# A change to a kernel

A Trainium2 kernel in Tile for eight cores. Each change is traced through the code before it is run; then its result is given, and at the end why.

## The inputs

From the reference program:

~~~python
D_MODEL = 1024
BATCH = 1
SEQ = 1024
DEPTH = 1
GRID_W = 64
CTX_LEN = 256
D_MIX = D_MODEL
D_SSM = D_MIX // 2
SSM_HEADDIM = 64
SSM_HEADS = D_SSM // SSM_HEADDIM
SSM_STATE = 128
SSM_GROUPS = 2
SSM_CONV = 5
SSD_CHUNK = 128
XBC_DIM = D_SSM + 2 * SSM_GROUPS * SSM_STATE
D_CONV = D_MIX - D_SSM
CONV_WIDTH = 31
IN_COLS = D_SSM + XBC_DIM + 2 * SSM_HEADS + 2 * D_CONV
PEER_HEADS = 8
PEER_KEY_DIM = 256
N_KEYS = 128
N_EXPERTS = N_KEYS * N_KEYS
PEER_TOPK = 16
PEER_BLOCK = 128
EPS = 1e-6
kernel_name = "hymba_ssd_conformer_peer_dit_layer"
_first_inputs = setup_float32
~~~

The reference program's inputs, by name, type and shape, before any split over the cores:

~~~text
x: bfloat16 [1, 1024, 1024]
c: bfloat16 [1, 1024]
ctx: bfloat16 [1, 256, 1024]
c_ctx: bfloat16 [1024]
ada_w: bfloat16 [1, 1024, 6144]
ada_b: bfloat16 [1, 6144]
norm1_w: bfloat16 [1, 1024]
norm2_w: bfloat16 [1, 1024]
w_in: bfloat16 [1, 1024, 2576]
ssm_conv_w: bfloat16 [1, 5, 1024]
ssm_conv_b: bfloat16 [1, 1024]
ssm_dt_bias: bfloat16 [1, 2, 8]
ssm_a_log: bfloat16 [1, 2, 8]
ssm_d: bfloat16 [1, 8]
ssm_norm_w: bfloat16 [1, 512]
cfm_conv_w: bfloat16 [1, 31, 512]
cfm_conv_b: bfloat16 [1, 512]
cfm_ln_w: bfloat16 [1, 512]
cfm_ln_b: bfloat16 [1, 512]
w_out: bfloat16 [1, 1024, 1024]
peer_wq: bfloat16 [1, 1024, 2048]
peer_subkeys: bfloat16 [1, 8, 2, 128, 128]
peer_u: bfloat16 [1, 16384, 1024]
peer_v: bfloat16 [1, 16384, 1024]
final_norm_w: bfloat16 [1024]
~~~

## The kernel

This version passes the check below. Parts that the changes do not touch are left out, as marked.

~~~python
import numpy as np
import ml_dtypes
import concourse.bass as bass
import concourse.tile as tile
from concourse import mybir
BF = mybir.dt.bfloat16
F32 = mybir.dt.float32
I32 = mybir.dt.int32
AF = mybir.ActivationFunctionType
OP = mybir.AluOpType
AX = mybir.AxisListType
RG = [list(range(8))]
CAND = [16 // (a + 1) for a in range(8)]
NC = 50
def input_shard_spec():
    ax = ("core_a", "core_b", "hbm")
    return {
        "ada_w": (None, None, ax),
        "ada_b": (None, ax),
        "peer_u": (None, ax, None),
        "peer_v": (None, ax, None),
    }
def _tables():
    i = np.arange(128)
    f = np.zeros((128, 5, 128), np.float32)
# ... lines 26 to 36 left out
    for r in range(8):
# ... lines 38 to 42 left out
        for c in range(8):
            for k in range(8):
                m[0, c, k] = c < k < r
                m[1, c, k] = r < k < c
            bias[0, c] = 0.0 if c < r else -30000.0
            bias[1, c] = 0.0 if c > r else -30000.0
        for k in range(8):
            m[0, 8, k] = k < r
            m[1, 8, k] = k > r
        row[2:146] = m.reshape(-1)
        row[146:164] = bias.reshape(-1)
        core[r] = row[None]
    pos = np.zeros((128, NC), np.int32)
    off = 0
    for a in range(8):
# ... lines 58 to 63 left out
    ints = np.zeros((128, 180), np.int32)
    ints[:, 0:128] = i[None, :]
    ints[:, 128:128 + NC] = pos
    return f, b.astype(ml_dtypes.bfloat16), core, ints
def kernel(tc, ins, outs):
    nc = tc.nc
    V, S, G, PE, SP = nc.vector, nc.scalar, nc.gpsimd, nc.tensor, nc.sync
    out = outs[0]
    tf, tb, tcore, tint = _tables()
    d_f = nc.inline_tensor(tf, name="tab_f")
    d_b = nc.inline_tensor(tb, name="tab_b")
    d_c = nc.inline_tensor(tcore, name="tab_core")
    d_i = nc.inline_tensor(tint, name="tab_i")
    pid = SP.partition_id()
    from contextlib import ExitStack
    es, mx = ExitStack(), ExitStack()
    with es:
        C = es.enter_context(tc.sbuf_pool(name="const", bufs=1))
        PS = es.enter_context(tc.psum_pool(name="ps", bufs=8))
        P = es.enter_context(tc.sbuf_pool(name="persist", bufs=1))
        def bank(shape, dtype=F32, name="bank"):
            return PS.tile(shape, dtype, name=name, tag="b")
        def mm(o, l, r, start, stop):
            PE.matmul(o, l, r, start=start, stop=stop)
        uid = [0]
        def rsqrt(ss, n, rows, scale, eps):
            uid[0] += 1
            u = uid[0]
            v = W.tile([128, n], F32, name=f"rv{u}", tag=f"rv{n}")
            y = W.tile([128, n], F32, name=f"ry{u}", tag=f"ry{n}")
            t = W.tile([128, n], F32, name=f"rt{u}", tag=f"rt{n}")
            r = rows
            V.tensor_scalar(v[r], ss, scale, eps, OP.mult, OP.add)
            V.tensor_scalar(t[r].bitcast(I32), v[r].bitcast(I32), 1, None, OP.logical_shift_right)
            V.tensor_scalar(y[r].bitcast(I32), t[r].bitcast(I32), -1.0, float(0x5F3759DF), OP.mult, OP.add)
            for _ in range(3):
                V.tensor_tensor(t[r], y[r], y[r], OP.mult)
                V.scalar_tensor_tensor(t[r], t[r], -0.5, v[r], OP.mult, OP.mult)
                V.scalar_tensor_tensor(y[r], t[r], 1.5, y[r], OP.add, OP.mult)
            return y
        cf = C.tile([128, 5, 128], F32, name="cf")
        cb = C.tile([128, 4, 128], BF, name="cb")
        ci = C.tile([128, 180], I32, name="ci")
        cc = C.tile([128, 168], F32, name="cc")
        ident, iota_b, mskF, mskB = cb[:, 0, :], cb[:, 1, :], cb[:, 2, :], cb[:, 3, :]
        triF, triB, sGT, sLT, ones32 = (cf[:, q, :] for q in range(5))
        xt = P.tile([128, 1024], BF, name="xt")
        skT = P.tile([128, 16, 128], BF, name="skT")
        xo = P.tile([128, 1024], F32, name="xo")
        g2b = P.tile([128, 1024], F32, name="g2b")
        fwb = P.tile([128, 1024], BF, name="fwb")
        h2T = P.tile([128, 8, 128], BF, name="h2T")
        M = mx.enter_context(tc.sbuf_pool(name="mixer", bufs=1))
        W = mx.enter_context(tc.sbuf_pool(name="work", bufs=2))
        sA = M.tile([128, 128], BF, name="sA")
        sB = M.tile([128, 128], BF, name="sB")
        sC = M.tile([128, 128], BF, name="sC")
        adaw = [P.tile([128, 768], BF, name=f"adaw{k}", tag="uv", bufs=16) for k in range(8)]
        w_in = P.tile([128, 8, 2576], BF, name="w_in", tag="big")
        xh = W.tile([4, 1024], BF, name="xh", tag="xn", bufs=3)
        ctx = [P.tile([128, 1024], BF, name=f"ctx{a}", tag="uv", bufs=16) for a in range(2)]
        rowb = M.tile([1, 1024 + 512], BF, name="rowb")
        srow = M.tile([1, 40], BF, name="srow")
        x2 = ins["x"][0]
        rows = lambda ap, p=128: ap.rearrange("(k p) -> k p", p=p)
        S.dma_start(sA[0:8], rows(ins["c"][0]))
        S.dma_start(sA[8:16], rows(ins["c_ctx"][:]))
# ... lines 131 to 135 left out
        for k in range(8):
            (SP if k % 2 == 0 else S).dma_start(adaw[k][:], aw[:, k])
        for a in range(2):
            SP.dma_start(ctx[a][:], ins["ctx"][0, a * 128:(a + 1) * 128, :])
        SP.dma_start(xh[0:2], x2[bass.ds((pid * 128 + 1022) % 1024, 2), :])
        SP.dma_start(xh[2:4], x2[bass.ds((pid * 128 + 128) % 1024, 2), :])
        SP.dma_start(cc[:], d_c[:].rearrange("a p f -> (a p) f")[bass.ds(pid * 128, 128), :])
        S.dma_start(sA[22:30], rows(ins["norm1_w"][0]))
# ... lines 144 to 146 left out
        S.dma_start(sA[46:50], rows(ins["ssm_norm_w"][0]))
        G.dma_start(srow[:, 0:16], ins["ssm_dt_bias"][0].rearrange("a b -> (a b)").unsqueeze(0))
        G.dma_start(srow[:, 16:32], ins["ssm_a_log"][0].rearrange("a b -> (a b)").unsqueeze(0))
        G.dma_start(srow[:, 32:40], ins["ssm_d"][:])
        G.dma_start(sB[0:40], ins["ssm_conv_w"][0].rearrange("k (j p) -> (k j) p", p=128))
# ... lines 152 to 162 left out
        smT = C.tile([128, 50], F32, name="smT")
        cvT = C.tile([128, 102], F32, name="cvT")
        vvT = C.tile([128, 34], F32, name="vvT")
# ... lines 166 to 168 left out
        th = W.tile([128, 16], F32, name="th_c")
        sc2 = C.tile([128, 2, 8], BF, name="sc2")
        S.activation(th[:], smT[:, 0:16], AF.Tanh, scale=0.5)
        V.scalar_tensor_tensor(sc2[:].rearrange("p a b -> p (a b)"), th[:], 1.0, smT[:, 0:16], OP.add, OP.mult)
        pa = bank([128, 512], name="pada")
        for i in range(6):
            for k in range(8):
                mm(pa[:, 2 * i:2 * i + 2], adaw[k][:, i * 128:(i + 1) * 128], sc2[:, :, k], k == 0, k == 7)
        modm = C.tile([128, 6, 2], F32, name="modm")
        moda = C.tile([128, 8, 12], F32, name="moda")
        V.scalar_tensor_tensor(modm[:], pa[:, 0:12].rearrange("p (i c) -> p i c", c=2), 0.5,
                               smT[:, 16:22].unsqueeze(2).to_broadcast([128, 6, 2]), OP.mult, OP.add)
        with tc.collective(replica_groups=RG, shared_outs=[moda[:]], sems=1) as c1:
            n1 = c1.remote_dma_broadcast_einops(moda[:], modm[:].rearrange("p i c -> p (i c)"),
                                                remote_sem=c1.sems[0], repeat="R p f -> S p R f")
            c1.wait_inc(c1.sems[0], n1, acquire=[moda[:]])
        mod = moda[:].rearrange("p r (i c) -> p (r i) c", c=2)
        junk = W.tile([128, 1024], BF, name="junk", bufs=1)
        ssx = C.tile([128, 8], F32, name="ssx")
        xn = W.tile([128, 1024], BF, name="xn", tag="xn", bufs=3)
        S.activation(junk[:], xt[:], AF.Square, accum_out=ssx[:, 0:1])
        r0 = rsqrt(ssx[:, 0:1], 1, slice(0, 128), 1 / 1024, 1e-6)
        V.tensor_scalar(xn[:], xt[:], r0[:, 0:1], None, OP.mult)
        px = bank([128, 8, 128], BF, name="px")
        for k in range(8):
            PE.transpose(px[:, k, :], xn[:, k * 128:(k + 1) * 128], ident)
        junk = W.tile([128, 1024], BF, name="junk", bufs=1)
        S.activation(junk[0:4], xh[:], AF.Square, accum_out=ssx[0:4, 1:2])
        r1 = rsqrt(ssx[0:4, 1:2], 1, slice(0, 4), 1 / 1024, 1e-6)
        xnh = W.tile([4, 1024], BF, name="xnh", tag="xn", bufs=3)
        V.tensor_scalar(xnh[:], xh[:], r1[0:4, 0:1], None, OP.mult)
        ph = bank([128, 8, 4], BF, name="ph")
        for k in range(8):
            PE.transpose(ph[:, k, :], xnh[:, k * 128:(k + 1) * 128], cb[0:4, 0, 0:4])
        pcx = []
        for a in range(2):
            junk = W.tile([128, 1024], BF, name="junk", bufs=1)
            S.activation(junk[:], ctx[a][:], AF.Square, accum_out=ssx[:, 2 + a:3 + a])
            ra = rsqrt(ssx[:, 2 + a:3 + a], 1, slice(0, 128), 1 / 1024, 1e-6)
            xc = W.tile([128, 1024], BF, name="xc", tag="xn", bufs=3)
            V.tensor_scalar(xc[:], ctx[a][:], ra[:, 0:1], None, OP.mult)
            pc = bank([128, 8, 128], BF, name="pc")
            for k in range(8):
                PE.transpose(pc[:, k, :], xc[:, k * 128:(k + 1) * 128], ident)
            pcx.append(pc)
        pt = bank([128, 1024], BF)
        PE.transpose(pt[:, 0:102], sB[0:102, :], cb[0:102, 0, 0:102])
        V.tensor_scalar(cvT[:], pt[:, 0:102], 0.5, None, OP.mult)
        pt = bank([128, 1024], BF)
        PE.transpose(pt[:, 0:34], sC[0:34, :], cb[0:34, 0, 0:34])
        V.tensor_scalar(vvT[:], pt[:, 0:34], 0.5, None, OP.mult)
        dgx = M.tile([128, 8, 5, 128], BF, name="dgx")
        dgh = P.tile([128, 2, 31, 128], BF, name="dgh", tag="t16")
        dgv = [P.tile([128, 8, 128], BF, name=f"dgv{q}", tag="uv", bufs=16) for q in range(5)]
        for j in range(8):
            for k in range(5):
                V.tensor_scalar(dgx[:, j, k], ident, cvT[:, k * 8 + j:k * 8 + j + 1], None, OP.mult)
        for j in range(2):
            for k in range(31):
                V.tensor_scalar(dgh[:, j, k], ident, cvT[:, 40 + j * 31 + k:41 + j * 31 + k], None, OP.mult)
        for j in range(2):
            for k in range(17):
                V.tensor_scalar(dgv[(j * 17 + k) // 8][:, (j * 17 + k) % 8], ident, vvT[:, j * 17 + k:j * 17 + k + 1], None, OP.mult)
        hrow = rowb[:, 0:1024]
        V.tensor_scalar(hrow, hrow, 0.5, None, OP.mult)
        one1 = C.tile([1, 128], BF, name="one1")
        V.memset(one1[:], 1.0)
        zp = M.tile([128, 2, 18, 64], BF, name="uva")
        V.memset(zp[:, :, 0], 0.0)
        V.memset(zp[:, :, 17], 0.0)
        uph = M.tile([128, 2, 2, 94], BF, name="uph")
        V.memset(uph[:], 0.0)
        xcT = M.tile([128, 6, 260], BF, name="xcT")
        V.memset(xcT[:, :, 0:2], 0.0)
        V.memset(xcT[:, :, 258:260], 0.0)
        pr = bank([128, 512], name="prow")
        mm(pr[:, 0:40], one1[:], srow[:], True, True)
        abc = C.tile([128, 16], F32, name="abc")
        dbc = C.tile([128, 8], F32, name="dbc")
        S.activation(abc[:], pr[:, 16:32], AF.Exp)
        V.tensor_scalar(abc[:], abc[:], -1.0, None, OP.mult)
        V.tensor_copy(dbc[:], pr[:, 32:40])
        ws1 = C.tile([128, 2, 8], F32, name="ws1")
        for c in range(2):
            V.scalar_tensor_tensor(ws1[:, c], mod[:, 8:16, c], 1.0, smT[:, 22:30], OP.add, OP.mult)
        hT = M.tile([128, 8, 132], BF, name="hT")
# ... lines 255 to 259 left out
        hh = W.tile([128, 8, 4], F32, name="hh")
# ... lines 261 to 264 left out
        hcT = M.tile([128, 8, 256], BF, name="hcT")
# ... lines 266 to 279 left out
        dt = C.tile([128, 48], F32, name="dt")
        ac = C.tile([128, 3, 16], F32, name="ac")
        t1 = W.tile([128, 48], F32, name="t1")
        t2 = W.tile([128, 48], F32, name="t2")
# ... lines 284 to 298 left out
        acum = C.tile([128, 64], F32, name="acum")
        V.tensor_copy(acum[:], pk[:, 0:64])
        totm = C.tile([128, 16], F32, name="totm")
        V.tensor_copy(totm[:], acum[:, 16:32])
        wst = C.tile([128, 3, 16], F32, name="wst")
        t3 = W.tile([128, 16], F32, name="t3")
# ... lines 305 to 308 left out
        eac = C.tile([128, 16], F32, name="eac")
# ... lines 310 to 316 left out
        thg = W.tile([128, 512], F32, name="thg", tag="th512")
        um = M.tile([128, 2, 128], BF, name="um")
        S.activation(thg[:], pgb[:], AF.Tanh, scale=0.5)
        V.scalar_tensor_tensor(um[:].rearrange("p a t -> p (a t)"), thg[:, 256:512], 1.0, pga[:, 256:512], OP.add, OP.mult)
        tota = C.tile([128, 8, 16], F32, name="tota")
        with tc.collective(replica_groups=RG, shared_outs=[zp[:], tota[:]], sems=1) as c2:
            n2 = c2.remote_dma_broadcast_einops(zp[:, :, 1:17, :].rearrange("p k r c -> p k (r c)"), um[:],
                                                remote_sem=c2.sems[0], repeat="R p k t -> S p k (R t)")
            n2 += c2.remote_dma_broadcast_einops(tota[:], totm[:], remote_sem=c2.sems[0], repeat="R p f -> S p R f")
            c2.wait_inc(c2.sems[0], n2, acquire=[zp[:], tota[:]])
        for j in range(2):
            V.scalar_tensor_tensor(uph[:, j, :, 15:79], thg[:, j * 128:(j + 1) * 128].rearrange("p (r c) -> p r c", c=64), 1.0,
                                   pga[:, j * 128:(j + 1) * 128].rearrange("p (r c) -> p r c", c=64), OP.add, OP.mult)
        xbT = M.tile([128, 8, 132], BF, name="xbT")
# ... lines 331 to 339 left out
        def silu2(o, ps, n):
            t = W.tile([128, 512], F32, name="ths", tag="th512")
            S.activation(t[:, 0:n], ps, AF.Tanh)
            V.scalar_tensor_tensor(o, t[:, 0:n], 1.0, ps, OP.add, OP.mult)
        def conv_t(src, j0, nj, t0, o):
            p = bank([128, 512], name="pcv")
            mm(p[:, 0:nj * 128], one1[:], rowb[:, j0 * 128:(j0 + nj) * 128], True, False)
            for j in range(nj):
                for k in range(5):
                    mm(p[:, j * 128:(j + 1) * 128], src[:, j0 + j, t0 + k:t0 + k + 128], dgx[:, j0 + j, k], False, j == nj - 1 and k == 4)
            silu2(o, p[:, 0:nj * 128], nj * 128)
        xs = M.tile([128, 512], BF, name="xs")
        Bn = M.tile([128, 256], BF, name="Bn")
        BCT = M.tile([128, 4, 128], BF, name="BCT")
# ... lines 354 to 361 left out
        silu2(BCT[:].rearrange("p a b -> p (a b)"), p[:], 512)
        def hb(ap):
            return ap.unsqueeze(2).to_broadcast([128, 8, 64])
        v3 = lambda ap: ap.rearrange("p (h c) -> p h c", c=64)
        xw = M.tile([128, 2, 512], BF, name="xw")
        stm = M.tile([128, 2, 512], BF, name="stm")
        sta = P.tile([128, 8, 1024], BF, name="sta", tag="t16")
# ... lines 369 to 374 left out
        with tc.collective(replica_groups=RG, shared_outs=[sta[:]], sems=1) as c3:
            n3 = c3.remote_dma_broadcast_einops(sta[:], stm[:].rearrange("p a b -> p (a b)"), remote_sem=c3.sems[0], repeat="R p f -> S p R f")
            c3.wait_inc(c3.sems[0], n3, acquire=[sta[:]])
        pbc = bank([128, 512], name="pbc")
        for g in range(2):
            mm(pbc[:, g * 128:(g + 1) * 128], BCT[:, g], BCT[:, 2 + g], True, True)
        MG = M.tile([128, 2, 2, 128], BF, name="MG")
# ... lines 382 to 384 left out
        ST = M.tile([128, 2, 8, 128], BF, name="ST")
        xd = M.tile([128, 2, 512], BF, name="xd")
        for d in range(2):
            V.tensor_tensor(v3(xd[:, d]), v3(xs[:]), hb(dt[:, d * 8:d * 8 + 8]), OP.mult)
            df = W.tile([128, 8, 128], F32, name="df", bufs=1)
# ... lines 390 to 397 left out
            ex = W.tile([128, 8, 128], BF, name="ex", bufs=1)
# ... lines 399 to 406 left out
        y0 = M.tile([128, 512], F32, name="y0")
# ... lines 408 to 412 left out
        thz = W.tile([128, 512], F32, name="thz", tag="th512")
        zs = M.tile([128, 512], BF, name="zs")
# ... lines 415 to 421 left out
        xsc = M.tile([128, 2, 512], BF, name="xsc")
        Bnc = M.tile([128, 2, 256], BF, name="Bnc")
        xwc = M.tile([128, 2, 2, 512], BF, name="xwc", tag="c4")
# ... lines 425 to 429 left out
        hc = M.tile([128, 2, 512], BF, name="hc")
# ... lines 431 to 442 left out
        cvh = M.tile([128, 256], BF, name="cvh")
# ... lines 444 to 449 left out
        st = W.tile([128, 6], F32, name="bnst")
        mv = W.tile([128, 2], F32, name="mv")
# ... lines 452 to 454 left out
        ln = M.tile([128, 512], BF, name="ln")
# ... lines 456 to 459 left out
        lnh = C.tile([128, 12], F32, name="lnh")
        V.tensor_scalar(lnh[:], smT[:, 38:50], 0.5, None, OP.mult)
        catT = M.tile([128, 8, 128], BF, name="catT")
        lt = W.tile([128, 4, 128], F32, name="lt", tag="th512")
        ltt = W.tile([128, 4, 128], F32, name="ltt", tag="th512")
# ... lines 465 to 469 left out
        lw = W.tile([128, 2, 9, 8], F32, name="lw", bufs=1)
        msel = cc[:, 2:146].rearrange("p (d s k) -> p d s k", d=2, s=9)
        for d in range(2):
            t = W.tile([128, 9, 8, 8], F32, name="lwt", tag="df", bufs=1)
# ... lines 474 to 479 left out
        wsr = C.tile([128, 2, 9, 8], F32, name="wsr")
        S.activation(wsr[:], lw[:], AF.Exp)
        for d in range(2):
            po = bank([128, 512], name="poff")
            srcs = ([8] + list(range(0, 7))) if d == 0 else ([8] + list(range(1, 8)))
            for n, s in enumerate(srcs):
                sw = W.tile([128, 512], BF, name="sw", bufs=3)
# ... lines 487 to 491 left out
            yt = W.tile([128, 512], F32, name="yt", tag="th512")
# ... lines 493 to 496 left out
        ssg = C.tile([128, 2], F32, name="ssg")
        for g in range(2):
            junk = W.tile([128, 1024], BF, name="junk", bufs=1)
            S.activation(junk[:, 0:256], gy[:, g * 256:(g + 1) * 256], AF.Square, accum_out=ssg[:, g:g + 1])
        rg = rsqrt(ssg[:], 2, slice(0, 128), 0.25 / 256, 1e-6)
        gn = M.tile([128, 512], BF, name="gn")
        for g in range(2):
            V.tensor_scalar(gn[:, g * 256:(g + 1) * 256], gy[:, g * 256:(g + 1) * 256], rg[:, g:g + 1], None, OP.mult)
        pgt = bank([128, 4, 128], BF, name="pgt")
        for j in range(4):
            PE.transpose(pgt[:, j], gn[:, j * 128:(j + 1) * 128], ident)
        V.tensor_tensor(catT[:, 0:4], pgt[:], lnh[:, 8:12].unsqueeze(2).to_broadcast([128, 4, 128]), OP.mult)
        wqo = P.tile([128, 8, 3072], BF, name="wqo", tag="big")
        w_out, wq = wqo[:, :, 0:1024], wqo[:, :, 1024:3072]
        SP.dma_start(w_out, ins["w_out"][0].rearrange("(k p) c -> p k c", p=128))
        g1b = W.tile([128, 1024], F32, name="g1b", tag="df", bufs=1)
        modf = C.tile([128, 16], F32, name="modf")
        V.tensor_copy(modf[:, 0:8], mod[:, 16:24, 0])
        V.tensor_copy(modf[:, 8:16], mod[:, 40:48, 0])
        id32 = C.tile([128, 128], F32, name="id32")
        V.tensor_copy(id32[:], ident)
        for w, dst in ((0, g1b), (8, g2b)):
            for q in range(2):
                p = bank([128, 512], name="pgb2")
                for k in range(4):
                    mm(p[:, k * 128:(k + 1) * 128], modf[:, w + q * 4 + k:w + q * 4 + k + 1].to_broadcast([128, 128]), id32[:], True, True)
                V.tensor_copy(dst[:, q * 512:(q + 1) * 512], p[:])
        for q in range(2):
# ... lines 525 to 528 left out
            V.tensor_tensor(xo[:, sl], p[:], g1b[:, sl], OP.mult)
            V.tensor_tensor(xo[:, sl], xo[:, sl], xt[:, sl], OP.add)
        ss2 = C.tile([128, 1], F32, name="ss2")
        junk = W.tile([128, 1024], BF, name="junk", bufs=1)
        S.activation(junk[:], xo[:], AF.Square, accum_out=ss2[:])
        r2 = rsqrt(ss2[:], 1, slice(0, 128), 1 / 1024, 1e-6)
        xn2 = W.tile([128, 1024], BF, name="xn2", tag="xn", bufs=3)
        V.tensor_scalar(xn2[:], xo[:], r2[:, 0:1], None, OP.mult)
        ws2 = C.tile([128, 8], F32, name="ws2")
        V.scalar_tensor_tensor(ws2[:], mod[:, 32:40, 0], 1.0, smT[:, 30:38], OP.add, OP.mult)
        ph2 = bank([128, 8, 128], BF, name="ph2")
        for k in range(8):
            PE.transpose(ph2[:, k, :], xn2[:, k * 128:(k + 1) * 128], ident)
        for k in range(8):
            if k % 2 == 0:
                V.tensor_scalar(h2T[:, k], ph2[:, k], ws2[:, k:k + 1], mod[:, 24 + k, 0:1], OP.mult, OP.add)
            else:
                S.activation(h2T[:, k], ph2[:, k], AF.Identity, bias=mod[:, 24 + k, 0:1], scale=ws2[:, k:k + 1])
        h2a = P.tile([128, 8, 8, 128], BF, name="h2a", tag="t16")
        with tc.collective(replica_groups=RG, shared_outs=[h2a[:]], sems=1) as c4:
            n4 = c4.remote_dma_broadcast_einops(h2a[:].rearrange("p r k t -> p r (k t)"), h2T[:].rearrange("p k t -> p (k t)"),
                                                remote_sem=c4.sems[0], repeat="R p f -> S p R f")
            c4.wait_inc(c4.sems[0], n4, acquire=[h2a[:]])
        for k in range(0, 8, 2):
            SP.dma_start(wq[:, k:k + 2], ins["peer_wq"][0].rearrange("(k p) c -> p k c", p=128)[:, k:k + 2])
        sk = M.tile([128, 16, 128], BF, name="sk", tag="c4")
        SP.dma_start(sk[:], ins["peer_subkeys"][0].rearrange("h q k d -> k (h q) d"))
        for q in range(2):
            p = bank([128, 8, 128], BF, name="psk")
            for k in range(8):
                PE.transpose(p[:, k], sk[:, q * 8 + k], ident)
            S.copy(skT[:, q * 8:(q + 1) * 8], p[:])
        UT = []
        for e in range(16):
            un = W.tile([128, 1024], BF, name="un", tag="xn", bufs=3)
            SP.dma_start(un[:], ins["peer_u"][0, e * 128:(e + 1) * 128, :])
            p = bank([128, 8, 128], BF, name="put")
            for k in range(8):
                PE.transpose(p[:, k], un[:, k * 128:(k + 1) * 128], ident)
            ut = P.tile([128, 8, 128], BF, name=f"ut{e}", tag="uv", bufs=16)
            (V.tensor_copy if e % 2 == 0 else S.copy)(ut[:], p[:])
            UT.append(ut)
        mx.close()
        R = es.enter_context(tc.sbuf_pool(name="peer", bufs=1, reuse_waits="tile"))
        W = es.enter_context(tc.sbuf_pool(name="work2", bufs=2, reuse_waits="tile"))
        qT = R.tile([128, 16, 128], BF, name="qT")
        for m in range(4):
            p = bank([128, 4, 128], name="pq")
            for i in range(4):
                for k in range(8):
                    c0 = (m * 4 + i) * 128
                    mm(p[:, i], wq[:, k, c0:c0 + 128], h2T[:, k], k == 0, k == 7)
            (V.tensor_copy if m % 2 == 0 else S.copy)(qT[:, m * 4:m * 4 + 4], p[:])
        sv = R.tile([128, 16, 16], F32, name="sv")
        for m in range(4):
            p = bank([128, 4, 128], name="psc")
            for i in range(4):
                mm(p[:, i], qT[:, m * 4 + i], skT[:, m * 4 + i], True, True)
            pk_ = W.tile([128, 4, 128], I32, name="spk", bufs=1)
            V.scalar_tensor_tensor(pk_[:], p[:].bitcast(I32), -128, ci[:, 0:128].unsqueeze(1).to_broadcast([128, 4, 128]),
                                   OP.bitwise_and, OP.bitwise_or)
            for i in range(4):
                x = pk_[:, i].bitcast(F32)
                a = m * 4 + i
                tm = W.tile([128, 128], F32, name="tm", bufs=1)
                V.max(sv[:, a, 0:8], x)
                V.match_replace(tm[:], sv[:, a, 0:8], x, -3.0e38)
                V.max(sv[:, a, 8:16], tm[:])
        ii = R.tile([128, 256], I32, name="ii")
        i12 = R.tile([128, 8, 2, 16], BF, name="i12")
        V.tensor_scalar(ii[:], sv[:].rearrange("p a b -> p (a b)").bitcast(I32), 127, None, OP.bitwise_and)
        V.tensor_copy(i12[:].rearrange("p a b c -> p (a b c)"), ii[:])
        cand = R.tile([128, 8, NC], F32, name="cand")
        s4 = sv[:].rearrange("p (h q) k -> p h q k", q=2)
        off = 0
        for a in range(8):
            n = CAND[a]
            V.tensor_tensor(cand[:, :, off:off + n], s4[:, :, 0, a:a + 1].to_broadcast([128, 8, n]), s4[:, :, 1, 0:n], OP.add)
            off += n
        V.tensor_tensor(cand[:, :, off:off + 8], s4[:, :, 0, 8:16], s4[:, :, 1, 0:1].to_broadcast([128, 8, 8]), OP.add)
        cp = R.tile([128, 8, NC], I32, name="cp")
        V.scalar_tensor_tensor(cp[:], cand[:].bitcast(I32), -256, ci[:, 128:128 + NC].unsqueeze(1).to_broadcast([128, 8, NC]),
                               OP.bitwise_and, OP.bitwise_or)
        best = R.tile([128, 8, 16], F32, name="best")
        for h in range(8):
            x = cp[:, h].bitcast(F32)
            tm = W.tile([128, NC], F32, name="tm2", bufs=1)
            V.max(best[:, h, 0:8], x)
            V.match_replace(tm[:], best[:, h, 0:8], x, -3.0e38)
            V.max(best[:, h, 8:16], tm[:])
        gt = R.tile([128, 8, 16], F32, name="gt")
        gs = R.tile([128, 8], F32, name="gs")
        V.tensor_tensor(gt[:], best[:], best[:, :, 0:1].to_broadcast([128, 8, 16]), OP.subtract)
        S.activation(gt[:], gt[:], AF.Exp)
        V.tensor_reduce(gs[:], gt[:], AX.X, OP.add)
        V.reciprocal(gs[:], gs[:])
        trp = R.tile([128, 3, 128], BF, name="trp")
        V.tensor_tensor(trp[:, 2].rearrange("p (h k) -> p h k", h=8), gt[:], gs[:].unsqueeze(2).to_broadcast([128, 8, 16]), OP.mult)
        ab = R.tile([128, 2, 128], I32, name="ab")
        abf = R.tile([128, 2, 128], BF, name="abf")
        bi = best[:].rearrange("p h k -> p (h k)").bitcast(I32)
        V.tensor_scalar(ab[:, 0], bi, 255, 4, OP.bitwise_and, OP.logical_shift_right)
        V.tensor_scalar(ab[:, 1], bi, 15, None, OP.bitwise_and)
        V.tensor_copy(abf[:], ab[:])
        late = P.tile([128, 24576], BF, name="late", tag="big")
        e4 = [late[:, 16384 + q * 2048:16384 + (q + 1) * 2048] for q in range(4)]
        for q in range(2):
            oh = e4[q].rearrange("p (m a) -> p m a", a=16)
            V.tensor_tensor(oh, abf[:, q].unsqueeze(2).to_broadcast([128, 128, 16]),
                            iota_b[:, 0:16].unsqueeze(1).to_broadcast([128, 128, 16]), OP.is_equal)
            o4 = oh.rearrange("p (h k) a -> p h k a", h=8)
            V.tensor_tensor(o4, o4, i12[:, :, q, :].unsqueeze(2).to_broadcast([128, 8, 16, 16]), OP.mult)
            with nc.allow_low_precision(reason="integers up to 127"):
                V.tensor_reduce(trp[:, q], oh, AX.X, OP.add)
        ptr = bank([128, 3, 128], BF, name="ptr")
        for q in range(3):
            PE.transpose(ptr[:, q], trp[:, q], ident)
        trT = R.tile([128, 3, 128], F32, name="trT")
        V.tensor_copy(trT[:], ptr[:])
        Gr = []
        for j in range(4):
            gsn = late[:, (j % 2) * 4096:(j % 2 + 1) * 4096].rearrange("p (i t) -> p i t", t=32)
            for q in range(2):
                e1 = e4[q * 2].rearrange("p (t i) -> p t i", i=128)
                e2 = e4[q * 2 + 1].rearrange("p (t i) -> p t i", i=128)
                for t in range(16):
                    tt = j * 32 + q * 16 + t
                    V.tensor_scalar(e1[:, t], iota_b, trT[:, 0, tt:tt + 1], None, OP.is_equal)
                    V.tensor_scalar(e2[:, t], iota_b, trT[:, 1, tt:tt + 1], trT[:, 2, tt:tt + 1], OP.is_equal, OP.mult)
                for b in range(4):
                    p = bank([128, 4, 128], name="pG")
                    for t in range(4):
                        mm(p[:, t], e2[:, b * 4 + t], e1[:, b * 4 + t], True, True)
                    t0 = q * 16 + b * 4
                    S.copy(gsn[:, :, t0:t0 + 4].rearrange("p i t -> p t i"), p[:])
            gr = R.tile([128, 8, 512], BF, name=f"gr{j}")
            Gr.append(gr)
            with tc.collective(replica_groups=RG, shared_outs=[gr[:]], sems=1) as cj:
                nj = cj.remote_dma_broadcast_einops(gr[:], gsn.rearrange("p (s i) t -> p s (i t)", s=8), remote_sem=cj.sems[0],
                                                    rearrange="R p S f -> S p R f")
                cj.wait_inc(cj.sems[0], nj, acquire=[gr[:]])
        A = R.tile([128, 16, 8, 128], BF, name="A")
        for e in range(16):
            pu = [bank([128, 512], name="pu") for _ in range(2)]
            for k in range(8):
                for hf in range(2):
                    mm(pu[hf][:].rearrange("p (r t) -> p r t", r=4), UT[e][:, k], h2a[:, hf * 4:hf * 4 + 4, k, :], k == 0, k == 7)
            for hf in range(2):
                S.activation(A[:, e, hf * 4:hf * 4 + 4, :], pu[hf][:].rearrange("p (r t) -> p r t", r=4), AF.Gelu)
        Vt = []
        for e in range(16):
            vt = P.tile([128, 1024], BF, name=f"vt{e}", tag="uv", bufs=16)
            SP.dma_start(vt[:], ins["peer_v"][0, e * 128:(e + 1) * 128, :])
            Vt.append(vt)
        fin = late[:, 8192:16384].rearrange("p (r d) -> p r d", r=8)
        yo = xo
        so = R.tile([128, 1024], BF, name="so")
        ssf = R.tile([128, 1], F32, name="ssf")
        ov = out[0].rearrange("(r j t) d -> j t r d", j=4, t=32)
        for j in range(4):
            ga = Gr[j][:].rearrange("p r (i t) -> p r i t", t=32)
            V.tensor_tensor(ga, ga, A[:, :, :, j * 32:(j + 1) * 32].rearrange("p i r t -> p r i t"), OP.mult)
            sj = e4[j % 2].rearrange("p (r d t) -> p r d t", r=8, t=32)
            for d in range(0, 8, 2):
                p = bank([128, 2, 8, 32], name="pv")
                for dd in range(2):
                    for e in range(16):
                        mm(p[:, dd], Vt[e][:, (d + dd) * 128:(d + dd + 1) * 128], ga[:, :, e, :], e == 0, e == 15)
                (S.copy if d % 4 == 0 else V.tensor_copy)(sj[:, :, d:d + 2, :].rearrange("p r d t -> p d r t"), p[:])
            rj = e4[2 + j % 2].rearrange("p (r f) -> p r f", r=8)
            with tc.collective(replica_groups=RG, shared_outs=[rj], sems=1) as cj:
                nj = cj.remote_dma_broadcast_einops(rj, sj.rearrange("p r d t -> p r (d t)"), remote_sem=cj.sems[0],
                                                    rearrange="R p S f -> S p R f")
                cj.wait_inc(cj.sems[0], nj, acquire=[rj])
            r = slice(32 * j, 32 * j + 32)
            for q in range(2):
                p = bank([128, 512], name="pfin")
                for d in range(4):
                    for s in range(8):
                        PE.matmul(p[r, d * 128:(d + 1) * 128], rj[:, s, (q * 4 + d) * 32:(q * 4 + d + 1) * 32], ident,
                                  start=s == 0, stop=s == 7, tile_position=(0, 32 * j))
                sl = slice(q * 512, (q + 1) * 512)
                V.tensor_tensor(p[r], p[r], g2b[r, sl], OP.mult)
                V.tensor_tensor(yo[r, sl], p[r], xo[r, sl], OP.add)
            S.activation(so[r], yo[r], AF.Square, accum_out=ssf[r])
            rf = rsqrt(ssf[r], 1, r, 1 / 1024, 1e-6)
            V.scalar_tensor_tensor(so[r], yo[r], rf[r, 0:1], fwb[r], OP.mult, OP.mult)
            with tc.collective(replica_groups=RG, shared_outs=[fin[r]], sems=1) as cj:
                nj = cj.remote_dma_broadcast_einops(fin[r], so[r], remote_sem=cj.sems[0], repeat="R p f -> S p R f")
                cj.wait_inc(cj.sems[0], nj, acquire=[fin[r]])
            SP.dma_start(ov[j], fin[r])
~~~

## The check

Each version is built for the chip and then run in the instruction-level simulator with its race detector on. The run must end, and the outputs must be finite and agree with the reference within bounds. A version can fail by a data race, a semaphore race, a deadlock, NaN or inf, wrong values, a read of memory that it has not written, or a refusal by the build. The simulator fills memory that was never written with NaN and refuses most reads of bytes that still belong to an earlier tile. Tile gives a tile its slot at its first write; tiles of one tag take their slots in the order in which the code first writes them, while other ready work may be reordered; a deadlock over slots is found when the kernel is built. The race detector takes semaphore waits and drains, with what follows from them, as order. Queue order serves between TensorE's matmuls and transposes, except in the row-tile case below; on another engine it does not order a compute instruction's write after an earlier compute instruction's read, whatever the distance. It also counts as data races, when nothing orders them, two engines on one PSUM bank and 32-partition quadrant, reads included; two matmuls from different row tiles of one tiling mode into one bank and quadrant; and two Pool instructions in which different Q7 cores both read or both write the same 16 partitions, the cores being counted from each operand's start partition. A wait on an engine's compute instruction covers its earlier compute instructions. Most reads of SBUF or PSUM bytes last written under another tensor's name are refused, padding included.

## Change 1, to the kernel above

~~~diff
--- before.py
+++ after.py
@@ -79,10 +79,10 @@
     es, mx = ExitStack(), ExitStack()
     with es:
         C = es.enter_context(tc.sbuf_pool(name="const", bufs=1))
-        PS = es.enter_context(tc.psum_pool(name="ps", bufs=8))
+        PS = es.enter_context(tc.psum_pool(name="ps", bufs=1))
         P = es.enter_context(tc.sbuf_pool(name="persist", bufs=1))
-        def bank(shape, dtype=F32, name="bank"):
-            return PS.tile(shape, dtype, name=name, tag="b")
+        def bank(shape, dtype=F32, name="bank", tag="b"):
+            return PS.tile(shape, dtype, name=name, tag=tag, bufs=5 if tag == "b" else 3)
         def mm(o, l, r, start, stop):
             PE.matmul(o, l, r, start=start, stop=stop)
         uid = [0]
@@ -207,7 +207,7 @@
             ra = rsqrt(ssx[:, 2 + a:3 + a], 1, slice(0, 128), 1 / 1024, 1e-6)
             xc = W.tile([128, 1024], BF, name="xc", tag="xn", bufs=3)
             V.tensor_scalar(xc[:], ctx[a][:], ra[:, 0:1], None, OP.mult)
-            pc = bank([128, 8, 128], BF, name="pc")
+            pc = bank([128, 8, 128], BF, name="pc", tag="u")
             for k in range(8):
                 PE.transpose(pc[:, k, :], xc[:, k * 128:(k + 1) * 128], ident)
             pcx.append(pc)
@@ -560,9 +560,9 @@
             S.copy(skT[:, q * 8:(q + 1) * 8], p[:])
         UT = []
         for e in range(16):
-            un = W.tile([128, 1024], BF, name="un", tag="xn", bufs=3)
+            un = W.tile([128, 1024], BF, name="un", bufs=2)
             SP.dma_start(un[:], ins["peer_u"][0, e * 128:(e + 1) * 128, :])
-            p = bank([128, 8, 128], BF, name="put")
+            p = bank([128, 8, 128], BF, name="put", tag="u")
             for k in range(8):
                 PE.transpose(p[:, k], un[:, k * 128:(k + 1) * 128], ident)
             ut = P.tile([128, 8, 128], BF, name=f"ut{e}", tag="uv", bufs=16)
@@ -590,7 +590,7 @@
             for i in range(4):
                 x = pk_[:, i].bitcast(F32)
                 a = m * 4 + i
-                tm = W.tile([128, 128], F32, name="tm", bufs=1)
+                tm = W.tile([128, 128], F32, name="tm", bufs=4)
                 V.max(sv[:, a, 0:8], x)
                 V.match_replace(tm[:], sv[:, a, 0:8], x, -3.0e38)
                 V.max(sv[:, a, 8:16], tm[:])
@@ -612,7 +612,7 @@
         best = R.tile([128, 8, 16], F32, name="best")
         for h in range(8):
             x = cp[:, h].bitcast(F32)
-            tm = W.tile([128, NC], F32, name="tm2", bufs=1)
+            tm = W.tile([128, NC], F32, name="tm2", bufs=4)
             V.max(best[:, h, 0:8], x)
             V.match_replace(tm[:], best[:, h, 0:8], x, -3.0e38)
             V.max(best[:, h, 8:16], tm[:])
@@ -632,33 +632,40 @@
         V.tensor_copy(abf[:], ab[:])
         late = P.tile([128, 24576], BF, name="late", tag="big")
         e4 = [late[:, 16384 + q * 2048:16384 + (q + 1) * 2048] for q in range(4)]
+        ia = late[:, 0:2048].rearrange("p (a m) -> p a m", a=16)
+        S.copy(ia, iota_b[:, 0:16].unsqueeze(2).to_broadcast([128, 16, 128]))
+        iot = R.tile([128, 128, 16], BF, name="iot")
         for q in range(2):
-            oh = e4[q].rearrange("p (m a) -> p m a", a=16)
-            V.tensor_tensor(oh, abf[:, q].unsqueeze(2).to_broadcast([128, 128, 16]),
-                            iota_b[:, 0:16].unsqueeze(1).to_broadcast([128, 128, 16]), OP.is_equal)
-            o4 = oh.rearrange("p (h k) a -> p h k a", h=8)
-            V.tensor_tensor(o4, o4, i12[:, :, q, :].unsqueeze(2).to_broadcast([128, 8, 16, 16]), OP.mult)
-            with nc.allow_low_precision(reason="integers up to 127"):
-                V.tensor_reduce(trp[:, q], oh, AX.X, OP.add)
+            x = e4[2 + q].rearrange("p (a h k) -> p a h k", a=16, h=8)
+            for a in range(16):
+                S.copy(x[:, a], i12[:, :, q, a:a + 1].to_broadcast([128, 8, 16]))
+        S.copy(iot[:], iota_b.unsqueeze(2).to_broadcast([128, 128, 16]))
+        for q in range(2):
+            oh = e4[q].rearrange("p (a m) -> p a m", a=16)
+            V.tensor_tensor(oh, abf[:, q].unsqueeze(1).to_broadcast([128, 16, 128]), ia, OP.is_equal)
+            V.tensor_tensor(oh, oh, e4[2 + q].rearrange("p (a m) -> p a m", a=16), OP.mult)
+            for n in (8, 4, 2):
+                V.tensor_tensor(oh[:, 0:n], oh[:, 0:n], oh[:, n:2 * n], OP.add)
+            V.tensor_tensor(trp[:, q], oh[:, 0], oh[:, 1], OP.add)
         ptr = bank([128, 3, 128], BF, name="ptr")
         for q in range(3):
             PE.transpose(ptr[:, q], trp[:, q], ident)
-        trT = R.tile([128, 3, 128], F32, name="trT")
+        trT = R.tile([128, 3, 128], BF, name="trT")
         V.tensor_copy(trT[:], ptr[:])
         Gr = []
         for j in range(4):
             gsn = late[:, (j % 2) * 4096:(j % 2 + 1) * 4096].rearrange("p (i t) -> p i t", t=32)
             for q in range(2):
-                e1 = e4[q * 2].rearrange("p (t i) -> p t i", i=128)
-                e2 = e4[q * 2 + 1].rearrange("p (t i) -> p t i", i=128)
-                for t in range(16):
-                    tt = j * 32 + q * 16 + t
-                    V.tensor_scalar(e1[:, t], iota_b, trT[:, 0, tt:tt + 1], None, OP.is_equal)
-                    V.tensor_scalar(e2[:, t], iota_b, trT[:, 1, tt:tt + 1], trT[:, 2, tt:tt + 1], OP.is_equal, OP.mult)
+                e1 = e4[q * 2].rearrange("p (i t) -> p i t", t=16)
+                e2 = e4[q * 2 + 1].rearrange("p (i t) -> p i t", t=16)
+                tb = lambda w: trT[:, w, j * 32 + q * 16:j * 32 + q * 16 + 16].unsqueeze(1).to_broadcast([128, 128, 16])
+                V.tensor_tensor(e1, iot[:], tb(0), OP.is_equal)
+                V.tensor_tensor(e2, iot[:], tb(1), OP.is_equal)
+                V.tensor_tensor(e2, e2, tb(2), OP.mult)
                 for b in range(4):
                     p = bank([128, 4, 128], name="pG")
                     for t in range(4):
-                        mm(p[:, t], e2[:, b * 4 + t], e1[:, b * 4 + t], True, True)
+                        mm(p[:, t], e2[:, :, b * 4 + t], e1[:, :, b * 4 + t], True, True)
                     t0 = q * 16 + b * 4
                     S.copy(gsn[:, :, t0:t0 + 4].rearrange("p i t -> p t i"), p[:])
             gr = R.tile([128, 8, 512], BF, name=f"gr{j}")
@@ -669,12 +676,11 @@
                 cj.wait_inc(cj.sems[0], nj, acquire=[gr[:]])
         A = R.tile([128, 16, 8, 128], BF, name="A")
         for e in range(16):
-            pu = [bank([128, 512], name="pu") for _ in range(2)]
-            for k in range(8):
-                for hf in range(2):
-                    mm(pu[hf][:].rearrange("p (r t) -> p r t", r=4), UT[e][:, k], h2a[:, hf * 4:hf * 4 + 4, k, :], k == 0, k == 7)
             for hf in range(2):
-                S.activation(A[:, e, hf * 4:hf * 4 + 4, :], pu[hf][:].rearrange("p (r t) -> p r t", r=4), AF.Gelu)
+                p = bank([128, 512], name="pu", tag="u")
+                for k in range(8):
+                    mm(p[:].rearrange("p (r t) -> p r t", r=4), UT[e][:, k], h2a[:, hf * 4:hf * 4 + 4, k, :], k == 0, k == 7)
+                S.activation(A[:, e, hf * 4:hf * 4 + 4, :], p[:].rearrange("p (r t) -> p r t", r=4), AF.Gelu)
         Vt = []
         for e in range(16):
             vt = P.tile([128, 1024], BF, name=f"vt{e}", tag="uv", bufs=16)
@@ -685,28 +691,16 @@
         so = R.tile([128, 1024], BF, name="so")
         ssf = R.tile([128, 1], F32, name="ssf")
         ov = out[0].rearrange("(r j t) d -> j t r d", j=4, t=32)
-        for j in range(4):
-            ga = Gr[j][:].rearrange("p r (i t) -> p r i t", t=32)
-            V.tensor_tensor(ga, ga, A[:, :, :, j * 32:(j + 1) * 32].rearrange("p i r t -> p r i t"), OP.mult)
-            sj = e4[j % 2].rearrange("p (r d t) -> p r d t", r=8, t=32)
-            for d in range(0, 8, 2):
-                p = bank([128, 2, 8, 32], name="pv")
-                for dd in range(2):
-                    for e in range(16):
-                        mm(p[:, dd], Vt[e][:, (d + dd) * 128:(d + dd + 1) * 128], ga[:, :, e, :], e == 0, e == 15)
-                (S.copy if d % 4 == 0 else V.tensor_copy)(sj[:, :, d:d + 2, :].rearrange("p r d t -> p d r t"), p[:])
-            rj = e4[2 + j % 2].rearrange("p (r f) -> p r f", r=8)
-            with tc.collective(replica_groups=RG, shared_outs=[rj], sems=1) as cj:
-                nj = cj.remote_dma_broadcast_einops(rj, sj.rearrange("p r d t -> p r (d t)"), remote_sem=cj.sems[0],
-                                                    rearrange="R p S f -> S p R f")
-                cj.wait_inc(cj.sems[0], nj, acquire=[rj])
+        def tail(j, rj):
             r = slice(32 * j, 32 * j + 32)
+            for n in (4, 2):
+                V.tensor_tensor(rj[:, 0:n], rj[:, 0:n], rj[:, n:2 * n], OP.add)
             for q in range(2):
                 p = bank([128, 512], name="pfin")
                 for d in range(4):
-                    for s in range(8):
+                    for s in range(2):
                         PE.matmul(p[r, d * 128:(d + 1) * 128], rj[:, s, (q * 4 + d) * 32:(q * 4 + d + 1) * 32], ident,
-                                  start=s == 0, stop=s == 7, tile_position=(0, 32 * j))
+                                  start=s == 0, stop=s == 1, tile_position=(0, 32 * j))
                 sl = slice(q * 512, (q + 1) * 512)
                 V.tensor_tensor(p[r], p[r], g2b[r, sl], OP.mult)
                 V.tensor_tensor(yo[r, sl], p[r], xo[r, sl], OP.add)
@@ -717,3 +711,23 @@
                 nj = cj.remote_dma_broadcast_einops(fin[r], so[r], remote_sem=cj.sems[0], repeat="R p f -> S p R f")
                 cj.wait_inc(cj.sems[0], nj, acquire=[fin[r]])
             SP.dma_start(ov[j], fin[r])
+        prev = None
+        for j in range(4):
+            ga = Gr[j][:].rearrange("p r (i t) -> p r i t", t=32)
+            V.tensor_tensor(ga, ga, A[:, :, :, j * 32:(j + 1) * 32].rearrange("p i r t -> p r i t"), OP.mult)
+            sj = e4[j % 2].rearrange("p (r d t) -> p r d t", r=8, t=32)
+            for d in range(0, 8, 2):
+                p = bank([128, 2, 8, 32], name="pv", tag="u")
+                for dd in range(2):
+                    for e in range(16):
+                        mm(p[:, dd], Vt[e][:, (d + dd) * 128:(d + dd + 1) * 128], ga[:, :, e, :], e == 0, e == 15)
+                (S.copy if d % 4 == 0 else V.tensor_copy)(sj[:, :, d:d + 2, :].rearrange("p r d t -> p d r t"), p[:])
+            rj = e4[2 + j % 2].rearrange("p (r f) -> p r f", r=8)
+            with tc.collective(replica_groups=RG, shared_outs=[rj], sems=1) as cj:
+                nj = cj.remote_dma_broadcast_einops(rj, sj.rearrange("p r d t -> p r (d t)"), remote_sem=cj.sems[0],
+                                                    rearrange="R p S f -> S p R f")
+                cj.wait_inc(cj.sems[0], nj, acquire=[rj])
+            if prev is not None:
+                tail(j - 1, prev)
+            prev = rj
+        tail(3, prev)
~~~

### Trace

1. Hunks in order.
- PSUM pool: one tag of 8 slots becomes `b` with 5 and `u` with 3.
- `pc`: moves to `u`.
- `un`: leaves `xn` for its own tag of 2 slots in `work`. `put` moves to `u`.
- `tm` and `tm2`: 1 to 4 slots.
- One-hot lookup: rank-major in `e4[q]`, with new `ia` in `late[:, 0:2048]`, ScalarE-filled `e4[2+q]`, new `iot` in `R`, and an add tree for `tensor_reduce`.
- `trT`: F32 to BF. `e1`, `e2` become (i, t) with t innermost, so matmul operands step 16 elements.
- `pu`: one bank at a time in `u`.
- Final loop: `tail` runs one trip late and pre-adds `rj`; `pv` uses `u`.

2. PSUM. 5 + 3 = 8 slots of one 2 KiB bank. `[128,8,128]` BF is 2048 B, `[128,512]` F32 is 2048 B, and `pv` at 2*8*32*4 is 2048 B. All fit.

3. Can the slots deadlock? In `u`, the two `pc` tiles take slots 0 and 1 and are held by `pcx`; `put` 0 takes slot 2, and `put` 1 needs one of the three freed. The `pc` readers are in left-out lines before `hcT` is used, and nothing printed there needs a `put`. In `b`, `px` and `ph` wait for the c1 collective while `pt`, `pt`, `prow` pass through; that is at most five, and the last three drain with no need of c1. Later left-out banks cannot be counted; no printed group holds more than five. No cycle is visible.

4. `ut` slots. Tag `uv` receives 8 `adaw`, 2 `ctx`, 5 `dgv`, then `ut0` as the sixteenth. `ut1` to `ut15` follow the `adaw`, `ctx` and `dgv` tiles. All are mixer tiles whose readers precede. Closed.

5. Lookup values. `x[:, a]` is `[128,8,16]`, filled from `i12[:, :, q, a:a+1]`, so entry (a, h, k) is the index of rank a for head h. `ia` entry (a, m) is a, so `is_equal` marks the rank. The tree with n = 8, 4, 2, then rows 0 + 1, sums 16 terms of which one is non-zero; integers to 127 are exact in bf16. Each in-place add has output equal to in0 and in1 disjoint from it, so no partial overlap arises. The result equals the old reduction.

6. Are `ia` and `x` overwritten early? `gsn` for j=0 writes `late[:, 0:4096]` over `ia`, and `e1` writes `e4[0]`, `e4[2]`. Those are the same tile `late`, so Tile's access history orders them after the `is_equal` and mult reads. `S.copy(ia, ...)` is the first write of `late`; it waits for `wqo`, last read by the `pq` matmuls, which need nothing from `late`. Closed.

7. `e1`, `e2`. `iot[i, t]` = i, and `tb(w)` broadcasts 16 columns of `trT` over 128 rows. First trip j=0, q=0 takes columns 0:16; last j=3, q=1 takes 112:128. The lambda is called in its own trip, and the table array `tb` was consumed earlier by `d_b`. `e2[:, :, b*4+t]` is `[128,128]` with a 32-byte step, inside dim 0 rules. `trT` in BF loses nothing, since `trp` was BF.

8. Final loop. Slot `e4[2]` is filled at j=0, read by `tail(0)` in trip 1, and refilled by the j=2 collective after those accesses in the code. `e4[3]`: filled j=1, read trip 2, refilled j=3. `shared_outs=[rj]` names the bytes, so their local accesses order it. `tail(3, prev)` reads the last one. The tree leaves `rj[:, 0:2]`, matching `range(2)` and `stop=s == 1`. Two bf16 add levels cost some rounding, far below a likely bound. Each `d` group in `pfin` ends before the next start clears the bank's bits, so sums hold.

9. SBUF in the mixer phase: does the extra `un` tag fit? Bytes per partition, padded to 32. `const` comes to 9,504. `persist`: 18,432 for `xt`, `skT`, `xo`, `g2b`, `fwb`, `h2T`; `uv` 32,768; `big` 49,152; `t16` 16,384; in all 116,736.
`mixer`: sA–sC 768, rowb 3,072, srow 96, dgx 10,240, uva 4,608, uph 768, xcT 3,136, hT 2,112, hcT 4,096, um 512, xbT 2,112, xs 1,024, Bn 512, BCT 1,024, xw 2,048, stm 2,048, MG 1,024, ST 4,096, xd 2,048, y0 2,048, zs 1,024, xsc 2,048, Bnc 1,024, c4 4,096, hc 2,048, cvh 512, ln 1,024, catT 2,048, gn 1,024; total 62,240.
`work` before: rsqrt 384, xn 6,144, th 128, junk 2,048, hh 256, t1/t2 768, t3 128, th512 4,096, df 4,096, ex 2,048, bnst/mv 128, lw 576, sw 3,072; total 23,872.
Before: 212,352. The Trainium skill's page SBUF gives about 208 KiB usable on trn2 after descriptor scratch, 212,992 bytes. The earlier version fits with 640 to spare. `un` adds 2 * 2,048 and `xn` keeps 3 slots for its other users: 216,448, over by 3,456.

10. The second phase. `mixer` and `work` are gone; 9,504 + 116,736 = 126,240 stays. `peer` before: 13,216 of small tiles, `trT` 1,536, `gr` 32,768, `A` 32,768, `so` and `ssf` 2,080; 82,368. `work2` before: 2,048 + 512 + 224 + 192 = 2,976. Sum 211,584, again under 212,992. After: `trT` −768, `iot` +4,096, `tm` +1,536, `tm2` +672, so 217,120, over by 4,128. No tag gives up that space.

11. Doubt on the limit: the page says "≈208 KiB", and a smaller reserve would admit both totals. Yet both phases of the earlier version end within 1,408 bytes below that figure, which suits a kernel packed against it. Left-out lines could only add tiles.

12. Weighing. Dataflow, slots and collectives close. Space does not: both phases exceed 212,992 bytes by more than 3 KiB, and the build meets that before anything runs. The forecast is a refusal for space; if more SBUF is usable, the riskiest new access is the in-place add on `rj`, closed by the later collective naming `shared_outs=[rj]`.

Verdict before the run: the build refuses it (chance of passing: 38 in 100).

### Result

The version was refused by the build.

~~~text
ValueError: Not enough space for pool "work" with 27.3125 kb per partition, max_allocated=0 in MemoryType.SB. There was 23.78125 kb per partition left
Pool allocated at kernel.py:133
~~~

## Trying a fix

Step 9 found it: pool "work" asks 27.3125 kb, its 23,872 bytes plus two `un` slots, against the 23.78125 kb left. It must lose 3,616 bytes. Step 10's `peer` and `work2` overrun, hidden behind this refusal, needs about 4,288.

~~~diff
--- before.py
+++ after.py
@@ -121,5 +121,5 @@
         adaw = [P.tile([128, 768], BF, name=f"adaw{k}", tag="uv", bufs=16) for k in range(8)]
         w_in = P.tile([128, 8, 2576], BF, name="w_in", tag="big")
-        xh = W.tile([4, 1024], BF, name="xh", tag="xn", bufs=3)
+        xh = W.tile([4, 1024], BF, name="xh", tag="xn", bufs=2)
         ctx = [P.tile([128, 1024], BF, name=f"ctx{a}", tag="uv", bufs=16) for a in range(2)]
         rowb = M.tile([1, 1024 + 512], BF, name="rowb")
@@ -186,5 +186,5 @@
         junk = W.tile([128, 1024], BF, name="junk", bufs=1)
         ssx = C.tile([128, 8], F32, name="ssx")
-        xn = W.tile([128, 1024], BF, name="xn", tag="xn", bufs=3)
+        xn = W.tile([128, 1024], BF, name="xn", tag="xn", bufs=2)
         S.activation(junk[:], xt[:], AF.Square, accum_out=ssx[:, 0:1])
         r0 = rsqrt(ssx[:, 0:1], 1, slice(0, 128), 1 / 1024, 1e-6)
@@ -196,5 +196,5 @@
         S.activation(junk[0:4], xh[:], AF.Square, accum_out=ssx[0:4, 1:2])
         r1 = rsqrt(ssx[0:4, 1:2], 1, slice(0, 4), 1 / 1024, 1e-6)
-        xnh = W.tile([4, 1024], BF, name="xnh", tag="xn", bufs=3)
+        xnh = W.tile([4, 1024], BF, name="xnh", tag="xn", bufs=2)
         V.tensor_scalar(xnh[:], xh[:], r1[0:4, 0:1], None, OP.mult)
         ph = bank([128, 8, 4], BF, name="ph")
@@ -206,5 +206,5 @@
             S.activation(junk[:], ctx[a][:], AF.Square, accum_out=ssx[:, 2 + a:3 + a])
             ra = rsqrt(ssx[:, 2 + a:3 + a], 1, slice(0, 128), 1 / 1024, 1e-6)
-            xc = W.tile([128, 1024], BF, name="xc", tag="xn", bufs=3)
+            xc = W.tile([128, 1024], BF, name="xc", tag="xn", bufs=2)
             V.tensor_scalar(xc[:], ctx[a][:], ra[:, 0:1], None, OP.mult)
             pc = bank([128, 8, 128], BF, name="pc", tag="u")
@@ -396,5 +396,5 @@
                     c = d * 8 + q * 4 + h
                     V.tensor_scalar(df[:, q * 4 + h], p[:, h * 128:(h + 1) * 128], acum[:, c:c + 1], 0.0, OP.subtract, OP.min)
-            ex = W.tile([128, 8, 128], BF, name="ex", bufs=1)
+            ex = W.tile([128, 8, 128], BF, name="ex", tag="junk", bufs=1)
             S.activation(ex[:], df[:], AF.Exp)
             for g in range(2):
@@ -533,5 +533,5 @@
         S.activation(junk[:], xo[:], AF.Square, accum_out=ss2[:])
         r2 = rsqrt(ss2[:], 1, slice(0, 128), 1 / 1024, 1e-6)
-        xn2 = W.tile([128, 1024], BF, name="xn2", tag="xn", bufs=3)
+        xn2 = W.tile([128, 1024], BF, name="xn2", tag="xn", bufs=2)
         V.tensor_scalar(xn2[:], xo[:], r2[:, 0:1], None, OP.mult)
         ws2 = C.tile([128, 8], F32, name="ws2")
@@ -613,5 +613,5 @@
         for h in range(8):
             x = cp[:, h].bitcast(F32)
-            tm = W.tile([128, NC], F32, name="tm2", bufs=4)
+            tm = W.tile([128, NC], F32, name="tm2", tag="tm", bufs=4)
             V.max(best[:, h, 0:8], x)
             V.match_replace(tm[:], best[:, h, 0:8], x, -3.0e38)
@@ -635,10 +635,10 @@
         ia = late[:, 0:2048].rearrange("p (a m) -> p a m", a=16)
         S.copy(ia, iota_b[:, 0:16].unsqueeze(2).to_broadcast([128, 16, 128]))
-        iot = R.tile([128, 128, 16], BF, name="iot")
+        iot = late[:, 8192:10240].rearrange("p (i t) -> p i t", t=16)
         for q in range(2):
             x = e4[2 + q].rearrange("p (a h k) -> p a h k", a=16, h=8)
             for a in range(16):
                 S.copy(x[:, a], i12[:, :, q, a:a + 1].to_broadcast([128, 8, 16]))
-        S.copy(iot[:], iota_b.unsqueeze(2).to_broadcast([128, 128, 16]))
+        S.copy(iot, iota_b.unsqueeze(2).to_broadcast([128, 128, 16]))
         for q in range(2):
             oh = e4[q].rearrange("p (a m) -> p a m", a=16)
@@ -660,6 +660,6 @@
                 e2 = e4[q * 2 + 1].rearrange("p (i t) -> p i t", t=16)
                 tb = lambda w: trT[:, w, j * 32 + q * 16:j * 32 + q * 16 + 16].unsqueeze(1).to_broadcast([128, 128, 16])
-                V.tensor_tensor(e1, iot[:], tb(0), OP.is_equal)
-                V.tensor_tensor(e2, iot[:], tb(1), OP.is_equal)
+                V.tensor_tensor(e1, iot, tb(0), OP.is_equal)
+                V.tensor_tensor(e2, iot, tb(1), OP.is_equal)
                 V.tensor_tensor(e2, e2, tb(2), OP.mult)
                 for b in range(4):
~~~

Two `xn` slots and `ex` sharing `junk` bring `work` to 23,872 bytes, 23.3125 kb. `iot` in the part of `late` that `fin` takes later, and `tm2` sharing `tm`, free 4,992 bytes, leaving about 704. `xh` and `xn` hold both slots until the transposes free one for `xnh`; no cycle shows. `fin` names the `iot` bytes in `shared_outs`. The left-out readers of `ex` and the change's unrun dataflow remain the risk. Chance of passing: 77 in 100.

The patched version passed the check.

The pass confirms that `work`, by the printed tiles 23,872 of 24,352 bytes, and the second phase fit; it was not run on a chip. The patch cures the fault. It gives up a slot of `xn`, separate slots for `ex` and `tm2`, and an `iot` fill before `late` has its slot. "about 4,288" and "about 704" assume that the missing 160 bytes lie in `const`, in `persist` or in the limit; if they lie in `mixer`, the numbers are 4,128 and 864. The left-out `ex` readers were guessed at.

## Why change 1 failed

Pools that are live together must fit one partition together: that rule comes from the message, and the Trainium skill's page SBUF gives the size, about 208 KiB. A tile in a shared tag costs nothing while the tag's slots are as large and as many; a tag of its own adds its slots, less any that the old tag gives back and any bytes by which the old tag's slots get smaller, and here `xn` kept its three, as large as before. Before the change `un` took its turn in the three slots of `xn`, and the old pool fitted with 480 bytes to spare.

The same rule governs the second phase, where `iot` and the extra `tm` and `tm2` slots were the growth. The message stops at `work`, so that refusal was not run; the shortage there rests on the printed tiles.

On a chip. The build refuses this version, so no program exists and nothing reaches a chip.

The trace in hindsight. The forecast was right, and step 9 decided it.

Step 9 is false in two numbers: "with 640 to spare" should be 480, and "over by 3,456" should be 3,616. The message leaves 24,352 bytes where the trace's sums leave 24,512. The missing 160 bytes lie in left-out tiles or in the limit, which the printed lines do not separate.

The result closes step 11's doubt about the limit for the mixer phase. Step 10's second shortage was not run. Step 3 rested on left-out lines for the `pc` readers; the patched version, with the same PSUM tags, passes the build, so no deadlock over slots is there.

To carry over. When a tile leaves a shared tag for its own tag in a nearly full SBUF, count the new slots as pure growth unless the old tag gives slots back or its slots get smaller, and add up each phase's live pools in padded bytes.
